# A change to a kernel

A Trainium2 kernel in raw Bass. Each change is traced through the code before it is run; then its result is given, and at the end why.

## The inputs

From the reference program:

~~~python
D_MODEL = 1024
BATCH = 1
SEQ = 256
DEPTH = 1
N_HEADS = 8
HEAD_DIM = 128
ATTN_WIDTH = N_HEADS * HEAD_DIM
ROPE_THETA = 10000.0
IDX_HEADS = 8
IDX_DIM = 64
IDX_TOPK_MAX = 256
Q_BLOCK = 32
SGU_GROUPS = 8
SGU_WIDTH = 1024
SGU_GROUP_DIM = SGU_WIDTH // SGU_GROUPS
CHUNK = 128
N_GROUPS = 4
EXPERTS_PER_GROUP = 8
N_EXPERTS = N_GROUPS * EXPERTS_PER_GROUP
TOP_K_INNER = 2
D_EXPERT = 256
NORM_EPS = 1e-6
SPLIT_SIZES = (ATTN_WIDTH, ATTN_WIDTH, ATTN_WIDTH,
               IDX_HEADS * IDX_DIM, IDX_DIM, IDX_HEADS,
               SGU_WIDTH, SGU_WIDTH,
               D_MODEL, D_MODEL)
D_IN_PROJ = sum(SPLIT_SIZES)
HEAD_DIM_2 = 64
A_HEADS = 4
B_HEADS = 4
C_HEADS = 8
C_KV_HEADS = 2
A_W = A_HEADS * HEAD_DIM_2
B_W = B_HEADS * HEAD_DIM_2
C_QW = C_HEADS * HEAD_DIM_2
C_KVW = C_KV_HEADS * HEAD_DIM_2
N_BRANCH = 3
IN_SIZES = (A_W, A_W, A_W, B_W, B_W, B_W, B_HEADS, C_QW, C_KVW, C_KVW, D_MODEL, D_MODEL, D_MODEL)
IN_COLS = sum(IN_SIZES)
MOBA_BLOCK = 256
def setup_inputs(seed=0):
    out = dict(first_inputs(seed))
    for name, value in second_inputs(seed + 1).items():
        if name != "x":
            out[name + "_2"] = value
    return out
def setup_inputs(seed=0):
    import zlib
    import numpy as np
    out = dict(_drawn_inputs(seed))
    spreads = {}
    factors = {'sgu_norm_g': 2.796,
     'b_router_group': 4.862,
     'b_router_expert': 3.831,
     'ln1_2': 2.712,
     'sinks_2': 5.041,
     'conv_b_2': 3.824,
     'ln2_2': 3.273}
    for name, (base, spread) in spreads.items():
        noise = np.random.default_rng([zlib.crc32(name.encode()), seed]).standard_normal(out[name].shape)
        drawn = base * np.exp(spread * noise) if base else spread * noise
        out[name] = __import__('jax').numpy.asarray(drawn.astype(out[name].dtype))
    for name, factor in factors.items():
        out[name] = (out[name] * factor).astype(out[name].dtype)
    return out
~~~

## The kernel

This version passes the check below. Parts that the changes do not touch are left out, as marked.

~~~python
import numpy as np
import concourse.bass as bass
from concourse import mybir
from contextlib import ExitStack
P = 128
S = 256
NT = S // P
D = 1024
KT = D // P
HEADS = 8
IDX_HEADS = 8
IDX_DIM = 64
SELECT = 64
GROUPS = 4
PER_GROUP = 8
EXPERTS = 32
FE = 256
BANK = 512
UNIT = 512
STAGES = 2
QUAD = 4
TOPK_ROUNDS = SELECT // 8
POOL_SPLITS = (("pc", 0), ("wo2", 0))
CAP = P // QUAD
QUADS = EXPERTS // QUAD
HEADS_A, HEADS_B, HEADS_C = 4, 4, 8
HD2 = 64
FFN_TILES = 22
FFN_UNITS = FFN_TILES // 2
WINDOW = 128
NEG = -1e30
EPS = 1e-6
SCALE1 = 128 ** -0.5
SCALE2 = HD2 ** -0.5
SKEW = P + S
# ... lines 36 to 63 left out
def schedule():
    units, steps = [], []
    def unit(name, i, fills, dmas=1):
        units.append({"name": name, "i": i, "dmas": dmas})
        n = len(units) - 1
        out = []
        for k, f in enumerate(fills):
            out.append({"op": "pj", "kind": name, "i": f, "unit": n, "first": k == 0})
        return out
    def at(kind, i=0):
        steps.append({"op": "at", "kind": kind, "i": i})
    at("vec", 0)
    steps.append({"op": "norm", "i": 0})
    steps.extend(unit("kiwi", 0, [0]))
    at("vec", 1)
# ... lines 79 to 89 left out
    for n, fill in enumerate(fills):
        if n < TOPK_ROUNDS:
            steps.append({"op": "topk", "i": n})
        steps.append(fill)
    for u in range(2):
        steps.extend(unit("sv", u, [2 * u, 2 * u + 1]))
    for u in range(2):
        steps.extend(unit("su", u, [2 * u, 2 * u + 1]))
    steps.append({"op": "sgunorm"})
    at("sguw", 0)
    at("sguw", 1)
# ... lines 101 to 105 left out
    for h in range(HEADS + 1):
# ... lines 107 to 113 left out
        if h < HEADS:
            steps.append(gates.pop(0))
        if h >= 1:
            at("av", h - 1)
# ... lines 118 to 120 left out
    for u in range(2):
        steps.extend(unit("wa", u, [2 * u, 2 * u + 1]))
        steps.extend(unit("wb", u, [2 * u, 2 * u + 1]))
    steps.extend(unit("wo", 0, [0, 1]))
    fills = unit("wo", 1, [2, 3])
    steps += [{"op": "splitrouter"}, fills[0], {"op": "normtile", "i": 1}, fills[1], {"op": "norm", "i": 1}]
    for kind in ("router", "logits", "rank"):
        steps.append({"op": "pj", "kind": kind, "i": 0, "unit": None, "first": False})
    steps.append({"op": "moe"})
    steps.append({"op": "between"})
    steps.append({"op": "norm", "i": 2})
    units_one = len(units)
    steps.extend(unit("kvc", 0, [0, 1], 2))
    at("cum")
# ... lines 135 to 143 left out
    for h in range(heads + 1):
# ... lines 145 to 148 left out
        if h < heads and gates:
            steps.append(gates.pop(0))
        if h >= 1:
            at("av", HEADS + h - 1)
    assert not gates
    steps.extend(unit("pab", 0, range(8), 2))
    steps.extend(unit("pc", 0, range(4), 2))
    steps.extend(unit("wo2", 0, [0, 1]))
    fills = unit("wo2", 1, [2, 3])
    steps += [{"op": "ffsplit"}, fills[0], {"op": "normtile", "i": 3}, fills[1], {"op": "norm", "i": 3}]
    steps.append({"op": "ffn"})
    steps.append({"op": "last"})
    spread_out = []
    for s in steps:
        if s["op"] == "norm" and s["i"] == 2:
            spread_out += [{"op": "split", "unit": units_one, "half": half} for half in range(2)]
        n = s.get("unit")
        if n is not None and n + 1 not in (units_one, len(units)):
            if s["first"]:
                spread_out += [{"op": "split", "unit": n + 1, "half": half} for half in range(2)]
            if s["kind"] == "kiwi":
                spread_out.append({"op": "trig"})
            spread_out.append(s)
        else:
            spread_out.append(s)
    steps = spread_out
    counts, where = {"pj": 0, "at": 0}, {}
# ... lines 176 to 181 left out
    for n, u in enumerate(units):
        u["stage"] = n % STAGES
        in_stage[u["stage"]] = in_stage.get(u["stage"], 0) + 16 * u["dmas"]
        u["loaded"] = in_stage[u["stage"]]
        u["read"] = max(s["n"] + 1 for s in steps if s["op"] == "pj" and s["unit"] == n)
        u["size"] = {"kiwi": KT * P, "kvc": KT * 260}.get(u["name"], KT * UNIT)
    for s in steps:
        if s["op"] == "split":
            u = units[s["unit"]]
            s["pool"] = s["half"] == 1 and (u["name"], u["i"]) in POOL_SPLITS
    return units, units_one, steps, counts, where
def two_blocks(nc, a, out):
    fp32, i32 = mybir.dt.float32, mybir.dt.int32
    ALU = mybir.AluOpType
    ACT = mybir.ActivationFunctionType
    X = mybir.AxisListType.X
    units, units_one, steps, counts, where = schedule()
    ctx = ExitStack()
    with ctx:
        def sb(name, shape, dt=fp32):
            return ctx.enter_context(nc.sbuf_tensor(name, shape, dt))
        def sem(name):
            return ctx.enter_context(nc.semaphore(name))
        r32 = mybir.dt.float32r
        KIB = 1024
        arena_kib = 206
        base = nc.sbuf_base + (-nc.sbuf_base) % 64
        ctx.enter_context(nc.sbuf_tensor("arena", [P, arena_kib * KIB // 4 + 16], fp32))
        def at_kib(name, kib, shape, dt=fp32):
            return nc.alloc_sbuf_tensor_at(name, shape, dt, offset=base + int(kib * KIB))
# ... lines 212 to 218 left out
        h_tok = at_kib("h_tok", 96, [P, NT, D])
        x_hi = at_kib("x_hi", 104, [P, KT, S], r32)
        x_lo = at_kib("x_lo", 112, [P, KT, S], r32)
        qk = at_kib("qk", 120, [P, 2 * KT * S])
# ... lines 223 to 279 left out
        def cell(n):
            used[0] += n
            assert used[0] <= 288
            return small[:, used[0] - n:used[0]]
# ... lines 284 to 312 left out
        ps = ctx.enter_context(nc.psum_tensor("ps", [P, 8, BANK], fp32))
        bias_rows = nc.dram_tensor("bias_rows", [12, P, SKEW], fp32).ap()
        loaded = [sem(f"loaded{n}") for n in range(STAGES)]
        hi_ready, lo_ready, pool_lo_ready = sem("hi_ready"), sem("lo_ready"), sem("pool_lo_ready")
        act_split, dve_split = sem("act_split"), sem("dve_split")
        router_in, router_done = sem("router_in"), sem("router_done")
        router_zero, rows_ready = sem("router_zero"), sem("rows_ready")
# ... lines 320 to 329 left out
        squares, pow_ready, xs_ready, norm_tr = sem("squares"), sem("pow_ready"), sem("xs_ready"), sem("norm_tr")
        xf_act, xf_dve = sem("xf_act"), sem("xf_dve")
        ang_ready, trig_ready = sem("ang_ready"), sem("trig_ready")
        rope_parts, rope_added = sem("rope_parts"), sem("rope_added")
# ... lines 334 to 340 left out
        router_exp, sel_ready, npass_ready = sem("router_exp"), sem("sel_ready"), sem("npass_ready")
        pos_updated = sem("pos_updated")
        moe_in = [sem(f"moe_in{n}") for n in range(5)]
        pick_ready, gate_pick_ready = sem("pick_ready"), sem("gate_pick_ready")
        gather_a, gather_b, spread_full, spread_ready = sem("gather_a"), sem("gather_b"), sem("spread_full"), sem("spread_ready")
        xg_a, xg_b, up_a, up_full = sem("xg_a"), sem("xg_b"), sem("up_a"), sem("up_full")
        silu_ready, act_ready, act_tr, actf_ready = sem("silu_ready"), sem("act_ready"), sem("act_tr"), sem("actf_ready")
        down_a, down_b, y_a, y_b, scattered = sem("down_a"), sem("down_b"), sem("y_a"), sem("y_b"), sem("scattered")
        scaled, squares_g, ms_ready, rstd_ready = sem("scaled"), sem("squares_g"), sem("ms_ready"), sem("rstd_ready")
        logf_ready, exp_f, ln_f, forget_ready, cum_ready = sem("logf_ready"), sem("exp_f"), sem("ln_f"), sem("forget_ready"), sem("cum_ready")
        esink_ready = sem("esink_ready")
        ff_up_in, ff_down_in = [sem(f"ff_up_in{n}") for n in range(2)], [sem(f"ff_down_in{n}") for n in range(2)]
        ff_hi, ff_lo, ffd_hi, ffd_lo = sem("ff_hi"), sem("ff_lo"), sem("ffd_hi"), sem("ffd_lo")
        ff_act_hi, ff_act_lo = sem("ff_act_hi"), sem("ff_act_lo")
        ff_up, ff_tap, ff_half, ff_conv, ff_silu, ff_act, ff_down = sem("ff_up"), sem("ff_tap"), sem("ff_half"), sem("ff_conv"), sem("ff_silu"), sem("ff_act"), sem("ff_down")
        y_ready = [sem(f"y_ready{n}") for n in range(NT)]
        block = ctx.enter_context(nc.Block())
        class Chain:
            def __init__(self, eng, done):
                self.eng, self.done, self.n = eng, done, 0
            def step(self, ins):
                self.n += 1
                ins.then_inc(self.done, 1)
                self.eng.wait_ge(self.done, self.n)
        def pj_wait_free(eng, n):
            if n >= 4:
                eng.wait_ge(pj_free[n % 4], n // 4)
        def at_wait_free(eng, n):
            if n >= 4:
                eng.wait_ge(at_free[n % 4], n // 4)
        def wait_read(eng, op, kind, i):
            n = where[kind, i]
            for b in range(4):
                if n >= b:
                    eng.wait_ge((pj_free if op == "pj" else at_free)[b], (n - b) // 4 + 1)
        def norm_bank(i, b):
            at = next(n for n, s in enumerate(steps) if s["op"] == "norm" and s["i"] == i)
            after = next(s for s in steps[at:] if s["op"] in ("pj", "ffn"))
            return (after.get("n", 0) + b) % 4
        def wait_split(eng, n):
            pool = sum(1 for s in steps if s["op"] == "split" and s["pool"] and s["unit"] <= n)
            eng.wait_ge(lo_ready, 2 * (n + 1) - pool)
            if pool:
                eng.wait_ge(pool_lo_ready, pool)
        def col(tensor, base, u):
            if isinstance(u, int):
                return tensor[:, base + 2 * u:base + 2 * u + 1]
            return tensor[:, bass.ds(u * 2 + base, 1)]
        def staged(n):
            return stage[:, units[n]["stage"], :]
        def staged3(n, cols=UNIT):
            return staged(n)[:, 0:KT * cols].rearrange("p (k c) -> p k c", c=cols)
        def parts(n, cols=UNIT):
            return [w[:, n % STAGES, 0:KT * UNIT // cols * cols].rearrange("p (k c) -> p k c", c=cols) for w in (w_hi, w_lo)]
        def ff_stage(p):
            return stage_b[:, :] if p == 0 else stage[:, 0, :]
        def ff_down_stage(p):
            return stage[:, 1, 2 * D * p:2 * D * (p + 1)]
        def head2(h):
            if h < HEADS_A:
                return "a", h // 2, 2 + h // 2, h % 2, h * HD2, h
            if h < HEADS_A + HEADS_B:
                b = h - HEADS_A
                return "b", 4 + b // 2, 6 + b // 2, b % 2, 256 + b * HD2, b
            c = h - HEADS_A - HEADS_B
            return "c", 8 + c % 4, 12, c // 4, 512 + (c // 4) * HD2, HEADS_A + c
        moe_up = [moe_ring[:, n, :].rearrange("p (e k c) -> p e k c", e=QUAD, k=4) for n in range(2)]
        moe_down = moe_ring[:, 2, :].rearrange("p (e f c) -> p e f c", e=QUAD, f=2)
        def expert_up(p, half, j):
            return up_odd[:, j, :, :] if (p, half) == (1, 0) and j < 2 else moe_up[half][:, j, :, :]
        def expert_down(p, j):
            if p == 0:
                return moe_down[:, j, :, :]
            return (down_odd_a if j < 2 else down_odd_b)[:, j % 2, :, :]
        def out2(h):
            kind, qt, _, half, _, _ = head2(h)
            return slice(half * HD2, half * HD2 + HD2), {"a": qt, "b": qt - 2, "c": qt - 4}[kind]
        @block.sync
        def _(eng):
            w_in = a["w_in"][0].rearrange("(k p) n -> p k n", p=P)
            w_in2 = a["w_in_2"][0].rearrange("(k p) n -> p k n", p=P)
            wa = a["w_branch_a"][0].rearrange("(k p) n -> p k n", p=P)
            wb = a["w_branch_b"][0].rearrange("(k p) n -> p k n", p=P)
            wo = a["w_out"][0].rearrange("(k p) n -> p k n", p=P)
            wo2 = a["w_o_2"][0].rearrange("(k p) n -> p k n", p=P)
            first = {"qi": QI0, "q": Q0, "k": K0, "v": V0, "su": SU0, "sv": SV0, "ga": GA0, "gb": GB0}
            def load(n):
                u = units[n]
                name, i, full = u["name"], u["i"], loaded[u["stage"]]
                if name == "kiwi":
                    eng.dma_start(staged3(n, P), w_in[:, :, KI0:KI0 + P]).then_inc(full, 16)
                elif name in first:
                    c = first[name] + i * UNIT
                    eng.dma_start(staged3(n), w_in[:, :, c:c + UNIT]).then_inc(full, 16)
                elif name in ("wa", "wb", "wo", "wo2"):
                    w = {"wa": wa, "wb": wb, "wo": wo, "wo2": wo2}[name]
                    eng.dma_start(staged3(n), w[:, :, i * UNIT:(i + 1) * UNIT]).then_inc(full, 16)
                elif name == "kvc":
# ... lines 439 to 450 left out
                elif name == "g2":
                    c = GATE0 + i * UNIT
                    eng.dma_start(staged3(n), w_in2[:, :, c:c + UNIT]).then_inc(full, 16)
                elif name == "pab":
                    dst = staged(n).rearrange("p (k c) -> p k c", c=D)
                    eng.dma_start(dst[:, 0:2, :], a["w_pa_2"][0].rearrange("(k p) n -> p k n", p=P)).then_inc(full, 16)
                    eng.dma_start(dst[:, 2:4, :], a["w_pb_2"][0].rearrange("(k p) n -> p k n", p=P)).then_inc(full, 16)
                elif name == "pc":
                    dst = staged(n).rearrange("p (k c) -> p k c", c=D)
                    src = a["w_pc_2"][0].rearrange("(j k p) n -> j p k n", j=2, p=HD2)
# ... lines 461 to 490 left out
            def load_up(q, p, half, experts=range(QUAD)):
                for j in experts:
                    e = slice(q * QUAD + j, q * QUAD + j + 1) if isinstance(q, int) else bass.ds(q * QUAD + j, 1)
                    src = w_up[half][:, e, :, :].rearrange("p e k n -> p (e k) n")
                    eng.dma_start(expert_up(p, half, j), src).then_inc(moe_in[4 if (p, half) == (1, 0) and j < 2 else half], 16)
            def load_down(q, p, experts=range(QUAD)):
                for j in experts:
                    e = slice(q * QUAD + j, q * QUAD + j + 1) if isinstance(q, int) else bass.ds(q * QUAD + j, 1)
                    src = w_down[:, e, :, :].rearrange("p e f n -> p (e f) n")
                    eng.dma_start(expert_down(p, j), src).then_inc(moe_in[2 + p], 16)
            def load_later_ups(q, p, it):
                for half in range(2):
                    eng.wait_ge((up_a, up_full)[half], it)
                    load_up(q, p, half, high if (p, half) == (1, 0) else range(QUAD))
            def load_rest(it0):
                with eng.Fori(0, QUADS // 2 - 1) as i:
                    for p in range(2):
                        load_later_ups(i * 2 + 1 + p, 1 - p, i * 2 + 1 + p + it0)
                        eng.wait_ge(down_b, i * 2 + 1 + p + it0)
                        load_down(i * 2 + 2 + p, p)
                        if p == 1:
                            load_up(i * 2 + 3, 1, 0, low)
                load_later_ups(QUADS - 1, 1, QUADS - 1 + it0)
# ... lines 514 to 537 left out
            with eng.If(passes > 1):
                with eng.Fori(1, passes) as r:
# ... lines 540 to 544 left out
                    load_rest(r * QUADS)
            for n in range(units_one, len(units)):
                if n == units_one + STAGES:
                    eng.wait_ge(bias_out, 16)
# ... lines 549 to 555 left out
                load(n)
            w_up2 = a["w_up_2"][0].rearrange("(k p) (b n) -> b p k n", p=P, b=2)
            w_down2 = a["w_down_2"][0].rearrange("(f p) n -> p f n", p=P)
            def load_ff(u, p):
                static = isinstance(u, int)
                if not static or u >= 2:
                    eng.wait_ge(ff_lo, u * 2 - 2)
                cols = slice(u * 256, u * 256 + 256) if static else bass.ds(u * 256, 256)
                for b in range(2):
                    dst = ff_stage(p).rearrange("p (k b c) -> p k b c", k=KT, b=2)[:, :, b, :]
                    eng.dma_start(dst, w_up2[b][:, :, cols]).then_inc(ff_up_in[p], 16)
                if not static or u >= 2:
                    eng.wait_ge(ffd_lo, u - 1)
                rows = slice(2 * u, 2 * u + 2) if static else bass.ds(u * 2, 2)
                eng.dma_start(ff_down_stage(p).rearrange("p (m c) -> p m c", m=2), w_down2[:, rows, :]).then_inc(ff_down_in[p], 16)
            assert len(units) % 2 == 1
            eng.wait_ge(dve_split, 12)
            wait_split(eng, len(units) - 2)
            load_ff(0, 0)
            wait_split(eng, len(units) - 1)
            load_ff(1, 1)
            eng.wait_ge(h_ready, 8)
            eng.dma_start(wide_g2, a["ln_f_2"].unsqueeze(0).broadcast_to([P, D])).then_inc(lnf_in, 16)
            with eng.Fori(1, FFN_UNITS // 2) as i:
                load_ff(i * 2, 0)
                load_ff(i * 2 + 1, 1)
            load_ff(FFN_UNITS - 1, 0)
            for t in range(NT):
                eng.wait_ge(y_ready[t], 1)
                eng.dma_start(out[0].rearrange("(t p) d -> p t d", p=P)[:, t, :], xs_tok[:, t, :]).then_inc(out_done, 16)
            eng.wait_ge(out_done, 16 * NT)
        @block.tensor
        def _(eng):
            mm = eng.matmul
            eng.wait_ge(consts_ready, 3)
            def three(out, still, moving, first, last):
                mm(out, still[0], moving[0], start=first, stop=False)
                mm(out, still[0], moving[1], start=False, stop=False)
                return mm(out, still[1], moving[0], start=False, stop=last)
            normed = []
            def wait_features(x, k):
                if normed and x[0] is x_hi:
                    eng.wait_ge(xf_dve, KT * normed[-1] + max(k, 1) + 1)
                    if k == KT - 1:
                        normed.clear()
            def by_features(bank, c0, w, c, x=(x_hi, x_lo), f0=0, k0=0, kt=KT):
                for k in range(kt):
                    wait_features(x, k)
                    last = three(ps[:, bank, c0:c0 + S], [p[:, k0 + k, c:c + P] for p in w], [p[:, f0 + k, :] for p in x],
                                 k == 0, k == kt - 1)
                return last
            def by_tokens(bank, c0, n, t, w, c, x=(x_hi, x_lo)):
                for k in range(KT):
                    wait_features(x, k)
                    last = three(ps[:, bank, c0:c0 + n], [p[:, k, t * P:(t + 1) * P] for p in x], [p[:, k, c:c + n] for p in w],
                                 k == 0, k == KT - 1)
                return last
            def fill_pj(s):
                n, kind, i = s["n"], s["kind"], s["i"]
                bank = n % 4
                if s["first"]:
                    wait_split(eng, s["unit"])
                pj_wait_free(eng, n)
                if s["unit"] is not None:
                    w = parts(s["unit"], {"kiwi": P, "kvc": 260, "pab": D, "pc": D}.get(kind, UNIT))
                if kind == "router":
                    eng.wait_ge(router_done, 1)
                    last = by_features(bank, 0, (router_hi, router_lo), 0)
                elif kind == "logits":
                    eng.wait_ge(rows_ready, 2)
                    for t in range(NT):
                        last = eng.transpose(ps[:, bank, 36 * t:36 * t + 36], router_rows[0:36, t * P:(t + 1) * P], ident[0:36, 0:36])
                elif kind == "rank":
                    eng.wait_ge(sel_ready, 1)
                    for t in range(NT):
                        for j in range(t + 1):
                            mm(ps[:, bank, 32 * t:32 * t + 32], tri[:, (t - j) * P:(t - j + 1) * P], e_cell[0][:, j, :],
                               start=(j == 0), stop=(j == t))
                    for j in range(NT):
                        last = mm(ps[:, bank, 64:96], tri[:, P:S], e_cell[0][:, j, :], start=(j == 0), stop=(j == 1))
                elif kind == "kiwi":
                    last = by_features(bank, 0, w, 0)
                elif kind in ("qi", "q", "k", "su", "ga", "gb", "g2", "qka", "qc"):
                    for m in range(2):
                        last = by_features(bank, m * S, w, ((i % 2) * 2 + m) * P)
                elif kind in ("v", "sv"):
                    last = by_tokens(bank, 0, BANK, i % 2, w, 0)
                elif kind == "wa":
                    if i == 0:
                        eng.wait_ge(dve_split, 4)
                    for m in range(2):
                        last = by_features(bank, m * S, w, ((i % 2) * 2 + m) * P, x=(ys_hi, ys_lo))
                elif kind == "wb":
                    if i == 0:
                        wait_read(eng, "at", "av", HEADS - 1)
                    for m in range(2):
                        last = by_features(bank, m * S, w, ((i % 2) * 2 + m) * P, x=(ya_hi, ya_lo))
                elif kind in ("wo", "wo2"):
                    if i == 0:
                        eng.wait_ge(dve_split, 8 if kind == "wo" else 12)
                    last = by_tokens(bank, 0, BANK, i % 2, w, 0)
                elif kind == "kvc":
                    if i == 0:
                        for t in range(NT):
                            last = by_tokens(bank, 132 * t, 132, t, w, P)
                    else:
                        last = by_features(bank, 0, w, 0)
                elif kind in ("vaqb", "kbvb"):
                    if (kind == "vaqb") == (i == 0):
                        for t in range(NT):
                            last = by_tokens(bank, S * t, 256, t, w, 0 if kind == "vaqb" else 256)
                    else:
                        for m in range(2):
                            last = by_features(bank, m * S, w, (256 if kind == "vaqb" else 0) + m * P)
                elif kind in ("pab", "pc"):
                    if kind == "pab" and i == 0:
                        wait_read(eng, "at", "av", HEADS + 15)
                    j, branch = (i // 2, i % 2) if kind == "pab" else (i, 2)
                    k0, f0, kt = ((0, 0, 2), (2, 2, 2), (0, 4, 4))[branch]
                    for m in range(2):
                        last = by_features(bank, m * S, w, (2 * j + m) * P, x=(o2_hi, o2_lo), f0=f0, k0=k0, kt=kt)
                last.then_inc(pj_full, 1)
            def fill_at(s):
                n, kind, i = s["n"], s["kind"], s["i"]
                bank = 4 + n % 4
                at_wait_free(eng, n)
                if kind == "vec":
                    eng.wait_ge(*((gain_in, 16) if i == 0 else (vec_in, 16 * 7)))
                    src, r = ((rows_a[0:8, :], 8), (rows_a, P), (rows_b, 88))[i]
                    last = eng.transpose(ps[:, bank, 0:r], src, ident[0:r, 0:r])
                elif kind == "wit":
                    eng.wait_ge(rows_ready, 1)
                    for t in range(NT):
                        last = eng.transpose(ps[:, bank, 8 * t:8 * t + 8], wi_rows[:, t * P:(t + 1) * P], ident[0:8, 0:8])
                elif kind == "relbias":
                    eng.wait_ge(tab_in, 16 * 3)
                    last = mm(ps[0:12, bank, 0:SKEW], rel_lhs, bucket, start=True, stop=True)
                elif kind == "score":
                    if i == 0:
# ... lines 695 to 738 left out
                        o = ps[half * HD2:half * HD2 + HD2, bank, 0:S]
                        v0, v1 = v_tok[:, 0, c:c + HD2], v_tok[:, 1, c:c + HD2]
                    mm(o, v0, ptb[:, i % 2, 0:S], start=True, stop=False)
                    last = mm(o[:, P:S], v1, ptb[:, i % 2, S:384], start=False, stop=True)
                elif kind == "cum":
                    eng.wait_ge(logf_ready, 1)
                    lf = logf.rearrange("p (t h) -> p t h", t=NT)
                    for t in range(NT):
                        for j in range(t + 1):
                            last = mm(ps[:, bank, 4 * t:4 * t + 4], tri[:, (t - j) * P:(t - j + 1) * P], lf[:, j, :],
                                      start=(j == 0), stop=(j == t))
                elif kind == "cumrow":
                    lf = logf.rearrange("p (t h) -> p t h", t=NT)
                    mm(ps[:, bank, 0:S], lf[:, 0, i:i + 1].broadcast_to([P, P]), tri[:, :], start=True, stop=False)
                    last = mm(ps[:, bank, P:S], lf[:, 1, i:i + 1].broadcast_to([P, P]), tri[:, 0:P], start=False, stop=True)
                last.then_inc(at_full, 1)
            def residual_into_psum():
                for b in range(4):
                    fills = sum(1 for s in steps[:steps.index(cur)] if s["op"] == "at" and s["n"] % 4 == b)
                    eng.wait_ge(at_free[b], fills)
                before = sum(1 for s in steps[:steps.index(cur)] if s.get("kind") in ("wo", "wo2"))
                eng.wait_ge(h_ready, before)
                for t in range(NT):
                    for hf in range(2):
                        mm(ps[:, 4 + 2 * t + hf, :], ident[:, :], h_tok[:, t, hf * BANK:(hf + 1) * BANK],
                           start=True, stop=False, skip_group_check=True)
            def norm(i):
                for t in range(NT):
                    eng.wait_ge(xs_ready, NT * i + t + 1)
                    for k in range(KT):
                        bank, c = norm_bank(i, k // 2), (k % 2) * S + t * P
                        fills = sum(1 for s in steps[:steps.index(cur)] if s["op"] == "pj" and s["n"] % 4 == bank)
                        if t == 0 and k % 2 == 0 and fills:
                            eng.wait_ge(pj_free[bank], fills)
                        last = eng.transpose(ps[:, bank, c:c + P], xs_tok[:, t, k * P:(k + 1) * P], ident[:, :])
                        if t == NT - 1 and k % 2 == 1:
                            last.then_inc(norm_tr, 1)
                    if t == 0 and i in (1, 3):
                        residual_into_psum()
                normed.append(i)
            def quad(it, p):
                eng.wait_ge(pick_ready, it + 1)
                eng.wait_ge(y_a, it + 1)
                eng.wait_ge(y_b, it + 1)
                for half in range(2):
                    for kk in range(4):
                        k = 4 * half + kk
                        for t in range(NT):
                            last = mm(ps[:, half, kk * P:(kk + 1) * P], xs_tok[:, t, k * P:(k + 1) * P],
                                      pick[:, t, :, :].rearrange("p e c -> p (e c)"), start=(t == 0), stop=(t == 1))
                    last.then_inc((gather_a, gather_b)[half], 1)
                eng.wait_ge(gate_pick_ready, it + 1)
                eng.wait_ge(actf_ready, it + 1)
                for t in range(NT):
                    last = eng.transpose(ps[:, 3, t * P:(t + 1) * P],
                                         pick_gate[:, t, :, :].rearrange("p e c -> p (e c)"), ident[:, :])
                last.then_inc(spread_full, 1)
                eng.wait_ge(act_ready, it + 1)
                for half in range(2):
                    eng.wait_ge((xg_a, xg_b)[half], it + 1)
                    if half == 0 and p == 1:
                        eng.wait_ge(moe_in[4], it * 16 + 16)
                    eng.wait_ge(moe_in[half], (it * 48 + (64 if p == 0 else 48)) if half == 0 else it * 64 + 64)
                    for kk in range(4):
                        k = 4 * half + kk
                        for j in range(QUAD):
                            last = mm(ps[CAP * j:CAP * (j + 1), 2, :], xg[:, k, CAP * j:CAP * (j + 1)],
                                      expert_up(p, half, j)[:, kk, :], start=(k == 0), stop=(k == KT - 1),
                                      skip_group_check=True)
                    last.then_inc((up_a, up_full)[half], 1)
                eng.wait_ge(act_ready, it + 2)
                for f in range(2):
                    last = eng.transpose(ps[:, 3, S + f * P:S + (f + 1) * P], act_tok[:, f * P:(f + 1) * P], ident[:, :])
                last.then_inc(act_tr, 1)
                eng.wait_ge(actf_ready, it + 2)
                eng.wait_ge(moe_in[2 + p], (it - p) * (8 * QUAD) + 16 * QUAD)
                for half in range(2):
                    for f in range(2):
                        for j in range(QUAD):
                            last = mm(ps[CAP * j:CAP * (j + 1), half, :], act_feat[:, f, CAP * j:CAP * (j + 1)],
                                      expert_down(p, j)[:, f, half * BANK:(half + 1) * BANK], start=(f == 0), stop=(f == 1),
                                      skip_group_check=True)
                    last.then_inc((down_a, down_b)[half], 1)
                eng.wait_ge(spread_ready, it + 1)
                for half in range(2):
                    eng.wait_ge((y_a, y_b)[half], it + 2)
                    for t in range(NT):
                        last = mm(ps[:, 4 + 2 * t + half, :], spread[:, t * P:(t + 1) * P],
                                  y_slots[:, half * BANK:(half + 1) * BANK], start=False, stop=False,
                                  skip_group_check=True)
                last.then_inc(scattered, 1)
            def moe():
                for primed in (y_a, y_b, act_ready, actf_ready, spread_full, scattered):
                    eng.sem_inc(primed, 1)
                eng.wait_ge(npass_ready, 1)
                passes = eng.value_load(npass_i[0:1, 0:1], min_val=1, max_val=S // CAP)
                with eng.Fori(0, passes) as r:
                    with eng.Fori(0, QUADS // 2) as i:
                        for p in range(2):
                            quad(r * QUADS + i * 2 + p, p)
# ... lines 839 to 841 left out
                def up(u, p):
                    eng.wait_ge(ff_lo, u * 2 + 2)
                    if not isinstance(u, int):
                        eng.wait_ge(ff_conv, u)
                    w = parts(1 - p)
                    for m in range(4):
                        last = by_features(2 * p + m // 2, (m % 2) * S, w, m * P)
                    last.then_inc(ff_up, 1)
# ... lines 850 to 881 left out
        def _(eng):
# ... lines 883 to 886 left out
            def squares_of(i, t):
                if i == 0:
                    eng.wait_ge(x_in[t], 16)
                else:
                    eng.wait_ge(h_ready, (3 if i == 1 else 7) + t)
                act(xs_tok[:, t, :], h_tok[:, t, :], ACT.Square, accum_out=ss[:, t:t + 1]).then_inc(squares, 1)
            def squares_of_psum(full, count):
                eng.wait_ge(full, count)
                two = lambda t: ps[:, 4 + 2 * t:6 + 2 * t, :].rearrange("p b n -> p (b n)")
                act(junk[:, 1, :], two(1), ACT.Square, accum_out=ss[:, 1:2]).then_inc(squares, 1)
                eng.wait_ge(scaled, 1 if full is scattered else 3)
                act(junk[:, 0, :], two(0), ACT.Square, accum_out=ss[:, 0:1]).then_inc(squares, 1)
            def between():
                eng.wait_ge(squares, 6)
                for t in range(NT):
                    eng.wait_ge(scaled, t + 1)
                    act(junk[:, t, :], h_tok[:, t, :], ACT.Square, accum_out=ss_g[:, t:t + 1]).then_inc(squares_g, 1)
            def norm(i):
# ... lines 905 to 910 left out
                if i == 0:
                    split(0, 0)
                    split(0, 1)
                    eng.wait_ge(vec_ready, 1)
                for b in range(4):
                    eng.wait_ge(norm_tr, 4 * i + b + 1)
                    for m in range(2):
                        k = 2 * b + m
                        act(x_hi[:, k, :], ps[:, norm_bank(i, b), m * S:(m + 1) * S], ACT.Copy, scale=vec[:, g0 + k:g0 + k + 1]).then_inc(xf_act, 1)
            def split(n, half):
                u = units[n]
                if half == 0:
                    eng.wait_ge(loaded[u["stage"]], u["loaded"])
                    if n >= STAGES:
                        eng.wait_ge(pj_full, units[n - STAGES]["read"])
                cols = slice(half * u["size"] // 2, (half + 1) * u["size"] // 2)
                act(w_hi[:, n % STAGES, cols], staged(n)[:, cols], ACT.Copy).then_inc(hi_ready, 1)
            def split_tiles(hi, src, f):
                act(hi[:, f:f + 2, :], src[:, f:f + 2, :], ACT.Copy).then_inc(act_split, 1)
            def evac_pj(s):
# ... lines 931 to 954 left out
                elif kind == "wb":
                    eng.wait_ge(merged_ready, i + 1)
                    split_tiles(x_hi, merged, 2 * i)
                elif kind == "pc":
                    eng.wait_ge(merged_ready, 4 + i + 1)
                    split_tiles(x_hi, merged2, 2 * i)
                elif kind == "kvc" and i == 1:
                    act(qk2_feat[:, 12, :], src[:, 0:S], ACT.Copy).then_inc(free, 1)
# ... lines 963 to 1010 left out
            def trig():
                eng.wait_ge(ang_ready, 1)
                act(sin_t, ang, ACT.Sin).then_inc(trig_ready, 1)
                eng.wait_ge(ang_ready, 2)
                act(cos_t, turns, ACT.Sin).then_inc(trig_ready, 1)
            def router():
                eng.wait_ge(router_exp, 1)
                act(g_cell[1], g_cell[0], ACT.Exp).then_inc(router_exp, 1)
                eng.wait_ge(router_exp, 3)
                act(one_cell[4], one_cell[3], ACT.Exp).then_inc(router_exp, 1)
# ... lines 1021 to 1038 left out
            def log_sigmoid():
                eng.wait_ge(exp_f, 1)
                act(lf2, logf, ACT.Exp, scale=-1.0).then_inc(exp_f, 1)
                eng.wait_ge(exp_f, 3)
                act(lf2, lf2, ACT.Ln).then_inc(ln_f, 1)
            def split_router():
                eng.wait_ge(router_in, 32)
                act(router_hi[:, :, :], w_router[:, :, :], ACT.Copy).then_inc(act_split, 1)
            def ff_split_up(u, p):
                eng.wait_ge(ff_up_in[p], (u - p) * 16 + 32)
                if not isinstance(u, int) or u >= 2:
                    eng.wait_ge(ff_up, u - 1)
                else:
                    eng.wait_ge(pj_full, units[len(units) - 2 + u]["read"])
                for half in range(2):
                    cols = slice(half * KT * UNIT // 2, (half + 1) * KT * UNIT // 2)
                    act(w_hi[:, 1 - p, cols], ff_stage(p)[:, cols], ACT.Copy).then_inc(ff_hi, 1)
# ... lines 1056 to 1080 left out
            for s in steps:
                if s["op"] == "split":
                    split(s["unit"], s["half"])
                elif s["op"] == "splitrouter":
                    split_router()
# ... lines 1086 to 1111 left out
        def _(eng):
# ... lines 1113 to 1115 left out
            def newton(y, m, tmp):
                step(tt(tmp, y, y, ALU.mult))
                step(tt(tmp, tmp, m, ALU.mult))
                step(ts(tmp, tmp, -0.5, 1.5, ALU.mult, ALU.add))
                step(tt(y, y, tmp, ALU.mult))
            def norm_tile(i, t):
                eng.wait_ge(pow_ready, (0, 2, None, 6)[i] + t + 1)
                one = slice(t, t + 1)
                newton(rstd[:, one], ms[:, one], nwt[:, one])
                ts(xs_tok[:, t, :], h_tok[:, t, :], rstd[:, one], None, ALU.mult).then_inc(xs_ready, 1)
            def norm(i):
# ... lines 1127 to 1132 left out
                if i == 0:
                    vectors(0)
                    split(0, 0)
                    split(0, 1)
                for k in range(KT):
                    if k % 2 == 0:
                        eng.wait_ge(xf_act, KT * i + k + 2)
                    stt(x_lo[:, k, :], ps[:, norm_bank(i, k // 2), (k % 2) * S:(k % 2 + 1) * S], vec[:, g0 + k:g0 + k + 1],
                        x_hi[:, k, :].bitcast(fp32), ALU.mult, ALU.subtract).then_inc(xf_dve, 1)
            def scale_psum(full, count, gain, gain_in):
                eng.wait_ge(gain_in, 16)
                eng.wait_ge(full, count)
                for t in range(NT):
                    if t == 1:
                        eng.wait_ge(squares, 5 if full is scattered else 9)
                    tt(h_tok[:, t, :], ps[:, 4 + 2 * t:6 + 2 * t, :].rearrange("p b n -> p (b n)"), gain, ALU.mult).then_inc(scaled, 1)
            def split(n, half):
                u = units[n]
                eng.wait_ge(hi_ready, 2 * n + half + 1)
                cols = slice(half * u["size"] // 2, (half + 1) * u["size"] // 2)
                tt(w_lo[:, n % STAGES, cols], staged(n)[:, cols], w_hi[:, n % STAGES, cols].bitcast(fp32), ALU.subtract).then_inc(lo_ready, 1)
            splits = [0]
            def split_tiles(lo, src, hi, f):
                splits[0] += 1
                eng.wait_ge(act_split, splits[0] + (splits[0] > 8))
                tt(lo[:, f:f + 2, :], src[:, f:f + 2, :], hi[:, f:f + 2, :].bitcast(fp32), ALU.subtract).then_inc(dve_split, 1)
            def split_router():
                eng.wait_ge(act_split, 9)
                tt(router_lo[:, :, :], w_router[:, :, :], router_hi[:, :, :].bitcast(fp32), ALU.subtract).then_inc(router_done, 1)
            def ff_split_up(u, p):
                for half in range(2):
                    eng.wait_ge(ff_hi, u * 2 + half + 1)
                    cols = slice(half * KT * UNIT // 2, (half + 1) * KT * UNIT // 2)
                    tt(w_lo[:, 1 - p, cols], ff_stage(p)[:, cols], w_hi[:, 1 - p, cols].bitcast(fp32), ALU.subtract).then_inc(ff_lo, 1)
            def turns_of_angles():
                eng.wait_ge(pos_in, 32)
                pos_f = k_feat[:, 5, :]
                step(eng.tensor_copy(pos_f, pos_i))
                for k in range(2):
                    last = ts(ang[:, k, :], pos_f, freq[:, k:k + 1], None, ALU.mult)
                step(last)
                magic = 12582912.0
                step(ts(turns, ang, float(1 / (2 * np.pi)), magic, ALU.mult, ALU.add))
                step(ts(turns, turns, magic, None, ALU.subtract))
            def angles():
# ... lines 1178 to 1180 left out
                c3 = float(np.float32(two_pi - c1 - c2))
                flat = lambda x: x.rearrange("p k t -> p (k t)")
                for c in (c1, c2, c3):
                    step(stt(flat(ang), flat(turns), -c, flat(ang), ALU.mult, ALU.add))
                step(ts(ang, ang, -3.1415925, 3.1415925, ALU.max, ALU.min))
                eng.sem_inc(ang_ready, 1)
                step(stt(flat(turns), flat(ang), -1.0, flat(ang), ALU.mult, ALU.max))
                step(ts(turns, turns, -1.0, float(np.pi / 2), ALU.mult, ALU.add))
                eng.sem_inc(ang_ready, 1)
            def vectors(i):
                c, f0, f1 = ((0, 0, 8), (0, 8, P), (P, 0, 88))[i]
                n = where["vec", i]
                eng.wait_ge(at_full, n + 1)
                step(eng.tensor_copy(vec[:, c + f0:c + f1], ps[:, 4 + n % 4, f0:f1]))
                eng.sem_inc(at_free[n % 4], 1)
                eng.sem_inc(vec_ready, 1)
# ... lines 1197 to 1214 left out
            def rope_key(n):
                eng.wait_ge(trig_ready, 2)
                for to in (0, IDX_DIM):
                    tt(rope_a[to:to + 64, 0, 0:S], ps[0:64, n % 4, 0:S], cos_t[0:64, 1, :], ALU.mult)
                    tt(rope_b[to + 32:to + 64, 0, 0:S], ps[0:32, n % 4, 0:S], sin_t[0:32, 1, :], ALU.mult)
                    last = tt(rope_b[to:to + 32, 0, 0:S], ps[32:64, n % 4, 0:S], sin_t[32:64, 1, :], ALU.mult)
                step(last)
                eng.sem_inc(pj_free[n % 4], 1)
                eng.sem_inc(rope_parts, 1)
                ropes[0] += 1
            def evac_pj(s):
# ... lines 1226 to 1234 left out
                elif kind in ("qi", "q", "k"):
                    eng.wait_ge(pj_full, n + 1)
                    rope(n, 2, kind == "qi")
                elif kind == "wa" or (kind == "pab" and i % 2 == 0):
                    eng.wait_ge(pj_full, n + 1)
                    j = i if kind == "wa" else i // 2
# ... lines 1241 to 1243 left out
                    stt(out[:, 2 * j:2 * j + 2, :], g[:, 2 * j:2 * j + 2, :], 1.0, two, ALU.add, ALU.mult).then_inc(free, 1)
                elif kind in ("wb", "pab", "pc"):
                    eng.wait_ge(pj_full, n + 1)
                    j = i // 2 if kind == "pab" else i
                    g = gate_ga if kind == "pc" else gate_sv
                    part = slice(2 * j, 2 * j + 2)
                    step(stt(g[:, part, :], g[:, part, :], 1.0, two, ALU.add, ALU.mult))
                    eng.sem_inc(free, 1)
                    if kind == "pab":
                        eng.sem_inc(gated, 1)
                        return
                    if kind == "pc":
                        eng.wait_ge(pab_added, j + 1)
                    m = merged if kind == "wb" else merged2
                    step(tt(m[:, part, :], m[:, part, :], g[:, part, :], ALU.add))
                    eng.sem_inc(merged_ready, 1)
                    for tiles in ([j - 1] if j > 0 else []) + ([3] if j == 3 else []):
                        split_tiles(x_lo, m, x_hi, 2 * tiles)
                elif kind in ("wo", "wo2"):
                    eng.wait_ge(pj_full, n + 1)
                    t, hf = i % 2, i // 2
# ... lines 1265 to 1278 left out
                elif kind == "kvc" and i == 0:
# ... lines 1280 to 1284 left out
                    eng.sem_inc(free, 1)
                    step(stt(logf, x, -1.0, x, ALU.mult, ALU.max))
                    eng.sem_inc(exp_f, 1)
                    eng.wait_ge(exp_f, 2)
# ... lines 1289 to 1293 left out
            def router(src, free):
                both = lambda x, w: x.unsqueeze(1).broadcast_to([P, NT, w])
                wide = lambda x, w: x.unsqueeze(2).broadcast_to([P, NT, w])
                step(tt(lg, src[:, 0:72].rearrange("p (t e) -> p t e", t=NT), both(b_router, 36), ALU.add))
                eng.sem_inc(free, 1)
                g, e = lg[:, :, 0:GROUPS], lg[:, :, GROUPS:]
                gmax, gsum, v1, vdiff, ex, den, g1, g2, best = one_cell[:4] + one_cell[4:9]
                step(eng.tensor_reduce(gmax, g, X, ALU.max))
                step(tt(g_cell[0], g, wide(gmax, GROUPS), ALU.subtract))
                eng.sem_inc(router_exp, 1)
                step(tt(g_cell[2], g, wide(gmax, GROUPS), ALU.is_equal))
                step(tt(g_cell[2], g_cell[2], both(falling[:, 0:GROUPS], GROUPS), ALU.mult))
                step(eng.tensor_reduce(best, g_cell[2], X, ALU.max))
                step(tt(g_cell[2], g_cell[2], wide(best, GROUPS), ALU.is_equal))
                eng.wait_ge(router_exp, 2)
                step(eng.tensor_reduce(gsum, g_cell[1], X, ALU.add))
                step(ts(g_cell[3], g_cell[2], 1.0, 1e30, ALU.subtract, ALU.mult))
                inner = lambda x: x.rearrange("p t (g e) -> p t g e", g=GROUPS)
                step(tt(inner(e_cell[1]), inner(e), g_cell[3].unsqueeze(3).broadcast_to([P, NT, GROUPS, PER_GROUP]), ALU.add))
                first, second, left = e_cell[2], e_cell[3], e_cell[4]
                def first_maximum(dst, x, m):
                    step(eng.tensor_reduce(m, x, X, ALU.max))
                    step(tt(dst, x, wide(m, EXPERTS), ALU.is_equal))
                    step(tt(dst, dst, both(falling, EXPERTS), ALU.mult))
                    step(eng.tensor_reduce(best, dst, X, ALU.max))
                    step(tt(dst, dst, wide(best, EXPERTS), ALU.is_equal))
                first_maximum(first, e_cell[1], v1)
                flat = lambda x: x.rearrange("p t e -> p (t e)")
                step(stt(flat(left), flat(first), -3e38, flat(e_cell[1]), ALU.mult, ALU.add))
                v2 = one_cell[9]
                first_maximum(second, left, v2)
                step(tt(vdiff, v2, v1, ALU.subtract))
                eng.sem_inc(router_exp, 1)
                step(tt(e_cell[0], first, second, ALU.add))
                eng.sem_inc(sel_ready, 1)
                eng.wait_ge(router_exp, 4)
# ... lines 1330 to 1332 left out
                step(tt(g2, g1, ex, ALU.mult))
                step(tt(e_cell[5], first, wide(g1, EXPERTS), ALU.mult))
                step(tt(e_cell[6], second, wide(g2, EXPERTS), ALU.mult))
                step(tt(e_cell[6], e_cell[5], e_cell[6], ALU.add))
            def ranks(n):
                src = ps[:, n % 4, :]
                far = 4096.0
                flat = lambda x: x.rearrange("p t e -> p (t e)")
                step(ts(flat(e_cell[7]), flat(e_cell[0]), far, far + 1.0, ALU.mult, ALU.subtract))
                eng.wait_ge(pj_full, n + 1)
# ... lines 1343 to 1555 left out
            def last_norm():
                eng.wait_ge(pow_ready, 9)
                newton(rstd, ms, nwt)
                eng.sem_inc(rstd_ready, 1)
                ts(xs_tok[:, 0, :], h_tok[:, 0, :], rstd[:, 0:1], None, ALU.mult).then_inc(y_ready[0], 1)
# ... lines 1561 to 1593 left out
            def select(out, in_, compare, fill, base, pattern, per_partition):
                return eng.affine_select(out=out, in_=in_, compare_op=compare, fill=fill, base=base,
                                         pattern=pattern, channel_multiplier=per_partition)
# ... lines 1597 to 1606 left out
            def power(count, tile=slice(0, NT)):
                eng.wait_ge(squares, count)
                step(eng.tensor_scalar(ms[:, tile], ss[:, tile], 1.0 / D, EPS, ALU.mult, ALU.add))
                eng.tensor_tensor(rstd[:, tile], ms[:, tile], half_neg[:, tile], ALU.pow).then_inc(pow_ready, 1)
# ... lines 1611 to 1671 left out
def kernel(**inputs):
# ... lines 1673 to 1676 left out
    for name, value in list(inputs.items()) + list(shape_constants().items()):
        v = np.ascontiguousarray(value)
        arrays[f"in_{name}"] = v
        args[name] = nc.dram_tensor(f"in_{name}", v.shape, mybir.dt.from_np(v.dtype), kind="ExternalInput").ap()
    y = nc.dram_tensor("out_y", (1, S, D), mybir.dt.float32, kind="ExternalOutput").ap()
# ... lines 1682 to 1685 left out
~~~

## The check

Each version is built for the chip and then run in the instruction-level simulator with its race detector on. The run must end, and the outputs must be finite and agree with the reference within bounds. A version can fail by a data race, a semaphore race, a deadlock, NaN or inf, wrong values, a read of memory that it has not written, or a refusal by the build. The simulator fills memory that was never written with NaN and refuses most reads of bytes that still belong to an earlier tile.

## Change 1, to the kernel above

~~~diff
--- before.py
+++ after.py
@@ -377,9 +377,10 @@
             at = next(n for n, s in enumerate(steps) if s["op"] == "norm" and s["i"] == i)
             after = next(s for s in steps[at:] if s["op"] in ("pj", "ffn"))
             return (after.get("n", 0) + b) % 4
-        def wait_split(eng, n):
-            pool = sum(1 for s in steps if s["op"] == "split" and s["pool"] and s["unit"] <= n)
-            eng.wait_ge(lo_ready, 2 * (n + 1) - pool)
+        def wait_split(eng, n, half=1):
+            done = [s for s in steps if s["op"] == "split" and (s["unit"], s["half"]) <= (n, half)]
+            pool = sum(s["pool"] for s in done)
+            eng.wait_ge(lo_ready, len(done) - pool)
             if pool:
                 eng.wait_ge(pool_lo_ready, pool)
         def col(tensor, base, u):
@@ -592,29 +593,34 @@
                 mm(out, still[0], moving[0], start=first, stop=False)
                 mm(out, still[0], moving[1], start=False, stop=False)
                 return mm(out, still[1], moving[0], start=False, stop=last)
-            normed = []
-            def wait_features(x, k):
-                if normed and x[0] is x_hi:
-                    eng.wait_ge(xf_dve, KT * normed[-1] + max(k, 1) + 1)
-                    if k == KT - 1:
-                        normed.clear()
+            coming = []
+            def wait_coming(k):
+                while coming and coming[0][0] <= k:
+                    coming.pop(0)[1]()
             def by_features(bank, c0, w, c, x=(x_hi, x_lo), f0=0, k0=0, kt=KT):
                 for k in range(kt):
-                    wait_features(x, k)
+                    wait_coming(k)
                     last = three(ps[:, bank, c0:c0 + S], [p[:, k0 + k, c:c + P] for p in w], [p[:, f0 + k, :] for p in x],
                                  k == 0, k == kt - 1)
                 return last
             def by_tokens(bank, c0, n, t, w, c, x=(x_hi, x_lo)):
                 for k in range(KT):
-                    wait_features(x, k)
+                    wait_coming(k)
                     last = three(ps[:, bank, c0:c0 + n], [p[:, k, t * P:(t + 1) * P] for p in x], [p[:, k, c:c + n] for p in w],
                                  k == 0, k == KT - 1)
                 return last
             def fill_pj(s):
                 n, kind, i = s["n"], s["kind"], s["i"]
                 bank = n % 4
-                if s["first"]:
+                if s["first"] and kind in ("pab", "pc"):
                     wait_split(eng, s["unit"])
+                elif s["first"]:
+                    for half in range(2):
+                        coming.append((half * KT // 2, lambda half=half: wait_split(eng, s["unit"], half)))
+                if kind in ("wo", "wo2") and i == 0:
+                    for k in range(0, KT, 2):
+                        coming.append((k, lambda k=k: eng.wait_ge(dve_split, (4 if kind == "wo" else 8) + k // 2 + 1)))
+                coming.sort(key=lambda c: c[0])
                 pj_wait_free(eng, n)
                 if s["unit"] is not None:
                     w = parts(s["unit"], {"kiwi": P, "kvc": 260, "pab": D, "pc": D}.get(kind, UNIT))
@@ -651,8 +657,6 @@
                     for m in range(2):
                         last = by_features(bank, m * S, w, ((i % 2) * 2 + m) * P, x=(ya_hi, ya_lo))
                 elif kind in ("wo", "wo2"):
-                    if i == 0:
-                        eng.wait_ge(dve_split, 8 if kind == "wo" else 12)
                     last = by_tokens(bank, 0, BANK, i % 2, w, 0)
                 elif kind == "kvc":
                     if i == 0:
@@ -775,7 +779,8 @@
                             last.then_inc(norm_tr, 1)
                     if t == 0 and i in (1, 3):
                         residual_into_psum()
-                normed.append(i)
+                for k in range(KT):
+                    coming.append((k, lambda k=k: eng.wait_ge(xf_dve, KT * i + max(k, 1) + 1)))
             def quad(it, p):
                 eng.wait_ge(pick_ready, it + 1)
                 eng.wait_ge(y_a, it + 1)
~~~

### Trace

1. The diff, hunk by hunk.
 - `wait_split(eng, n, half=1)`: the `lo_ready` threshold changes from `2 * (n + 1) - pool` to `len(done) - pool`, where `done` is filtered out of `steps`. `pool_lo_ready` stays. The sync queue calls it too.
 - `normed`/`wait_features` become `coming`/`wait_coming`, a list of deferred PE waits keyed by k.
 - `fill_pj`: the wait on a whole unit stays for `pab` and `pc`. Other units get two deferred half waits at k=0 and k=4. `wo`/`wo2` get four deferred `dve_split` waits.
 - The blanket `dve_split` 8/12 wait is removed.
 - PE `norm`: `normed.append(i)` becomes eight deferred `xf_dve` waits.

2. `xf_dve` waits. The old threshold was `KT * normed[-1] + max(k, 1) + 1`, and the new one is `KT * i + max(k, 1) + 1`. For i=0 this gives 2, 2, 3, ..., 8 in both versions. The lambda binds `k=k`, and `i` is the parameter of that `norm` call, so it stays fixed. The old list was consulted only when `x[0] is x_hi`. After the norms the printed consumers are `kiwi`, `router`, `kvc` and the ffn `up`, all on the default x with kt=8, so the list drains at k=7. The values agree.

3. `dve_split` waits. For `wo`, k=0, 2, 4, 6 gives 5, 6, 7, 8. For `wo2` it gives 9, 10, 11, 12. The DVE `split_tiles` calls for `wb` run in the order tiles 0, 1, 2, 3 and write `x_lo[:, f:f+2]` with f=2*tile, one increment each. Tile k/2 is therefore covered before feature k is read. Each DVE subtract waited on `act_split` for the matching `x_hi` pair, so `x_hi` is covered through it. These hold.

4. Could a deferred lambda fire in a later fill with the wrong `s`? `s` is the parameter of that `fill_pj` call, and the entries at k=0 and k=4 pop in the first `by_features`/`by_tokens` of the same call, since all such kinds use kt=8. `pab` and `pc` (kt 2 and 4) wait at once. Nothing stays behind.

5. Now the count in `wait_split`. The old value for unit n was `2*(n+1)` minus pool: two halves for each of units 0..n. The new value is the number of "split" entries in `steps` with (unit, half) <= (n, half). Which units have such entries?
 - `spread_out` adds `{"op": "split", "unit": n + 1, "half": half}` at the first fill of unit n, so from units 0, 1, 2, ... it yields units 1, 2, 3, ....
 - `units_one` is skipped there and added at `norm` with i == 2.
 - No printed expression gives unit 0: `n + 1` is at least 1, and `units_one` is well above 0.

6. Where is unit 0 split, then? In ACT `norm`: `if i == 0: split(0, 0); split(0, 1)`. In DVE `norm`: `if i == 0: vectors(0); split(0, 0); split(0, 1)`. These are direct calls. Each DVE one ends with `.then_inc(lo_ready, 1)`, so unit 0 contributes two increments that `steps` does not list. Some of `schedule` is left out, but a step for unit 0 there would split it twice and upset DVE's `hi_ready >= 2 * n + half + 1` numbering, which the passing count `2 * (n + 1)` also contradicts.

7. Values by hand, with no pool split yet.
 - Unit 0: half 0 and half 1 need `lo_ready` >= 0. The right values are 1 and 2.
 - Unit 1: half 0 needs 1, half 1 needs 2. The right values are 3 and 4.
 - Unit 5: 9 and 10. The right values are 11 and 12.
 - Last unit L, with pool p: 2L - p instead of 2L + 2 - p.
 Every wait is short by two, so it asks only for the previous unit's halves. Pool splits change the count equally in old and new, so they do not repair it.

8. Is unit 0 closed by something else? `kiwi` at k=0 waits `xf_dve >= 2`. DVE issues its unit-0 splits before the `x_lo` instructions that raise `xf_dve`, and the Trainium skill's PSUM page states that the VectorE queue is strict FIFO. That neighbouring wait probably hides the zero.

9. Is unit 1 closed? Its splits are placed in `steps` just before the `kiwi` pj. ACT `split(1, 0)` waits for `loaded`, copies 2048 columns into `w_hi[:, 1, ...]` and raises `hi_ready` to 3. DVE subtracts into `w_lo[:, 1, ...]` and raises `lo_ready` to 3, then 4. PE reaches unit 1's first fill with thresholds 1 and 2, both already met by unit 0. The `xf_dve` entries were drained by `kiwi`. A first fill among the first four pj numbers gets no bank wait from `pj_wait_free` (`if n >= 4`). A vec transpose between them waits on `vec_in`, which says nothing about `lo_ready`. So the matmuls read `w_hi`/`w_lo` slot 1 with no wait on ACT's or DVE's writes.

10. Might later bank waits supply the order? At n >= 4, `pj_wait_free` needs a drain of fill n-4. For two-fill units that belongs to an earlier unit. DVE interleaves split n+1 after unit n's first fill step, so some later cases may be hidden by such a drain, but unit 1 is not.

11. The sync queue calls the same function. `wait_split(eng, len(units) - 1)` before `load_ff(1, 1)` now passes once unit L-1 is split. `load_ff(1, 1)` writes `stage[:, 0, :]`, and L is even (`assert len(units) % 2 == 1`), so unit L's raw weights are in that slot. `dve_split >= 12` comes from `pc`, before unit L is split. The DMA may overwrite weights still being split: a second unordered pair.

12. Which report comes first? The earliest uncovered place on the PE is unit 1: PE reads slot 1 of `w_hi`/`w_lo` while ACT and DVE write it, across engines and with no semaphore between them. The PE work on `kiwi` is 24 matmuls, short beside two 2048-column ACT copies and two DVE subtracts, so the read can also meet unwritten bytes. That might surface as NaN or an unwritten read, but the missing order exists on every schedule and the race detector is on. No wait grew too large, so a deadlock is not expected. The forecast is a data race on the split weights.

Verdict before the run: it fails with a data race (chance of passing: 4 in 100).

### Result

The version failed with a data race.

~~~text
RaceCondition: Single-core race (core 0)
READ(w_hi_50) without proper synchronization with prior op WRITE(w_hi_50) which is Activation instruction #15, but this READ is only synchronized with Activation instructions through #14.
Prior Instruction I-5268 : ACT Activation wait:S[loaded1]>=16 out=[dt.float32r@w_hi_50_set+4096:[[8192, 128], [1, 2048]]] in=[dt.float32@stage_49_set+4096:[[8192, 128], [1, 2048]], 0, 1, 0] func=ActivationFunctionType.Copy  update:S[hi_ready]++1
Current Instruction I-784 :  PE Matmult wait:S[lo_ready]>=1 out=[dt.float32@ps_set+512:[[4096, 128], [1, 256]]] in=[dt.float32r@x_hi_57_set:[[2048, 128], [1, 256]], dt.float32r@w_hi_50_set+4096:[[8192, 128], [1, 128]]] start_tensor_calc=True stop_tensor_calc=False tile_size=(128, 128) tile_position=(0, 0) 
~~~

## Trying a fix

Steps 5 to 9 found this fault. The matmul I-784 on `w_hi_50` at +4096, slot 1, waits only `S[lo_ready]>=1`, the value step 7 gives for unit 1, half 0, where 3 is right. The repair must count unit 0's two direct splits, in the one function that both the PE and sync queues call.

~~~diff
--- before.py
+++ after.py
@@ -381,5 +381,5 @@
             done = [s for s in steps if s["op"] == "split" and (s["unit"], s["half"]) <= (n, half)]
             pool = sum(s["pool"] for s in done)
-            eng.wait_ge(lo_ready, len(done) - pool)
+            eng.wait_ge(lo_ready, 2 * n + half + 1 - pool)
             if pool:
                 eng.wait_ge(pool_lo_ready, pool)
~~~

With `2 * n + half + 1 - pool`, unit 1 waits for 3 and 4, and half 1 gives back the old `2 * (n + 1) - pool`, so the sync queue is as before. Pool counts are unchanged. The remaining risk is the half split itself: eight feature tiles halve evenly for UNIT, P and 260 columns, but a left-out wait may have leaned on the earlier whole-unit or `dve_split` wait. Neither shows in the printed lines. Chance of passing: 85 in 100.

The patched version passed the check.

The run confirms that `2 * n + half + 1 - pool` gives enough order at both half waits; the patched version was not run on a chip. The patch cures the fault: unit 1 again waits for its own splits. It gives up neither the half-by-half waits nor the deferred `dve_split` waits. `wait_split` is the one place to mend, and half 1 restores the sync queue's threshold. No run tested that queue's wait alone.

## Why change 1 failed

Where no other wait gives the order, a wait on a semaphore that is only raised, like `lo_ready`, must count every increment of it that comes before the one it needs, listed in `steps` or not; the rule comes from the code. The old formula, `2 * (n + 1) - pool`, counted by unit number, so unit 0's direct splits were in it. A chip could be harmed too: the Trainium skill's big-picture page says engines synchronize only through semaphores. No chip run is shown.

The trace in hindsight. Steps 5 to 7 decided it, and step 9 named the very pair that was reported. Two sentences of the trace are wrong, and neither changes the verdict. Step 7's "Every wait is short by two" does not hold for unit 0, half 0, where its own values, 0 and 1, differ by one. Step 10 puts split n+1 after unit n's first fill step, but `spread_out` places the split entries before that fill, as step 9 says; the DVE loop over `steps` is not printed. Step 8 said the `xf_dve` wait "probably hides the zero" for unit 0; the reported pair is unit 1's, consistent with that but not proof. Step 11's second fault, the early `load_ff(1, 1)` into `stage[:, 0, :]`, is absent from the patched version, whose last threshold is again 2L + 2 - p; no run shows it failing. Step 6 touches left-out `schedule` lines, and the message's threshold supports it.

To carry over. When a semaphore threshold written as a formula is replaced by a count over a step list, check that each increment of that semaphore up to the one needed is counted, by an entry in the list or by an added term, including increments made by direct calls outside the list.
